# A change to a kernel

A Trainium2 kernel in raw Bass. Each change is traced through the code before it is run; then its result is given, and at the end why.

## The inputs

From the reference program:

~~~python
D_MODEL = 1024
BATCH = 1
SEQ = 128
DEPTH = 2
DEC_BATCH = 1
DEC_SEQ = 256
PAST_LEN = 128
GRID_W = 64
HEAD_DIM = 64
ATTN_SCALE = HEAD_DIM ** -0.5
H_A = 4
W_A = H_A * HEAD_DIM
RET_CHUNK = 64
GN_EPS = 1e-5
H_B = 6
KV_B = 2
W_B = H_B * HEAD_DIM
KV_W_B = KV_B * HEAD_DIM
WINDOW = 128
BAND_BLOCK = 128
ROPE_BASE = 10000.0
H_C = 6
W_C = H_C * HEAD_DIM
NA_ROWS = 8
NA_COLS = 16
NA_QBLK = 16
NA_KCOLS = 32
MIX_WIDTH = W_A + W_B + W_C
SPLIT_POINTS = (W_A, 2 * W_A, 3 * W_A, 4 * W_A, 4 * W_A + W_B, 4 * W_A + W_B + KV_W_B,
                4 * W_A + W_B + 2 * KV_W_B, 4 * W_A + W_B + 2 * KV_W_B + W_C,
                4 * W_A + W_B + 2 * KV_W_B + 2 * W_C)
IN_WIDTH = 4 * W_A + W_B + 2 * KV_W_B + 3 * W_C
N_EXPERTS = 64
TOP_K = 6
N_GROUPS = 8
TOPK_GROUPS = 4
D_EXPERT = 256
D_SHARED = 256
ROUTE_SCALE = 2.5
MOE_BLOCK = 128
ALPHA = (2 * DEPTH) ** 0.25
BETA = (8 * DEPTH) ** -0.25
LN_EPS = 1e-5
NEG_INF = -1e30
~~~

The reference program's inputs, by name, type and shape:

~~~text
x_prompt: float32 [1, 128, 1024]
x_sample: float32 [1, 256, 1024]
state_ret_fwd: float32 [1, 2, 4, 64, 64]
state_ret_bwd: float32 [1, 2, 4, 64, 64]
cache_win_k: float32 [1, 2, 2, 128, 64]
cache_win_v: float32 [1, 2, 2, 128, 64]
cache_na_k: float32 [1, 2, 6, 128, 64]
cache_na_v: float32 [1, 2, 6, 128, 64]
c: float32 [1, 1024]
c_ctx: float32 [1024]
w_in: float32 [2, 1024, 2816]
w_out: float32 [2, 1024, 1024]
ret_decay_fwd: float32 [2, 4]
ret_decay_bwd: float32 [2, 4]
ret_gn_g: float32 [2, 256]
ret_gn_b: float32 [2, 256]
win_sink: float32 [2, 6]
na_rpb: float32 [2, 6, 15, 31]
w_mod: float32 [2, 1024, 6144]
b_mod: float32 [2, 6144]
ln1_g: float32 [2, 1024]
ln1_b: float32 [2, 1024]
ln2_g: float32 [2, 1024]
ln2_b: float32 [2, 1024]
w_router: float32 [2, 1024, 64]
b_router: float32 [2, 64]
w_expert_gu: float32 [2, 64, 1024, 512]
w_expert_down: float32 [2, 64, 256, 1024]
w_shared_gu: float32 [2, 1024, 512]
w_shared_down: float32 [2, 256, 1024]
~~~

## The kernel

This version passes the check below. Parts that the changes do not touch are left out, as marked.

~~~python
import numpy as np
import concourse.bass as bass
from concourse import mybir
from contextlib import ExitStack
F32 = mybir.dt.float32
F32R = mybir.dt.float32r
I32 = mybir.dt.int32
ALU = mybir.AluOpType
ACT = mybir.ActivationFunctionType
AX = mybir.AxisListType
P = 128
DM = 1024
KD = DM // P
DEPTH = 2
TILES = 3
TOK = TILES * P
HD = 64
CH = 512
W_IN = 2816
QA, KA, VA, GA, QB, KB, VB, QC, KC, VC = 0, 256, 512, 768, 1024, 1408, 1536, 1664, 2048, 2432
H_A, H_B, H_C = 4, 6, 6
# ... lines 22 to 27 left out
E = 64
TOPK = 6
F = 256
# ... lines 31 to 33 left out
ND = 6
# ... lines 35 to 38 left out
    for _ in range(6):
# ... lines 40 to 54 left out
MODC = 6 * DM // CH
INC = (W_IN + CH - 1) // CH
OUTC = DM // CH
CHUNKS = MODC + INC + OUTC + 1
EARLY = 4
# ... lines 60 to 67 stand in the diff
    j = np.arange(P)[None, :]
# ... lines 69 to 82 left out
    c0 = np.clip(qc - 8, 0, 48)
# ... lines 84 to 91 left out
        pos = np.arange(P) + P * t
# ... lines 93 to 108 left out
    cap, row, col = np.zeros(P), np.zeros(P), np.zeros(P)
# ... lines 110 to 115 left out
    put("empty", np.tile([1.0 * FAR, 1.0 * FAR, 0.0], NCOL)[None, :])
# ... lines 117 to 125 stand in the diff
        names += [("sA", h, 0), ("sA", h, 1)]
    names += [("oA", h) for h in range(H_A)] + [("state",)]
    for g in range(12 + 1):
        if g < 12:
            names += [("s", g, i) for i in range(3)]
# ... lines 131 to 142 stand in the diff
    uses = [0] * 8
    out = {}
# ... lines 145 to 153 stand in the diff
    soft = [(m, t, h) for t in range(TILES) for m in "BC" for h in (0, 3)]
    with ExitStack() as ctx:
        begins = {}
        def sb(name, cols, dt=F32, rows=P):
# ... lines 158 to 160 left out
        def rounded(name, base, cols, at=0):
# ... lines 162 to 167 stand in the diff
        cst = sb("cst", NCONST)
        xmT = sb("xmT", KD * TOK)[:].rearrange("p (k t) -> p k t", k=KD)
        rows = sb("rows", DM)
        condT = sb("condT", KD * 2)[:].rearrange("p (k c) -> p k c", c=2)
        cmisc = sb("cmisc", 512)
        A = sb("arena_a", TILES * W_IN + 15 * TOK)
        B = sb("arena_b", 12288)
        psum = [ctx.enter_context(nc.psum_tensor(f"bank{i}", [P, 512], F32)) for i in range(8)]
# ... lines 176 to 178 left out
        class Carve:
            def __init__(self, base, at=0):
                self.base, self.at = base, at
            def __call__(self, n):
                self.at += n
                assert self.at <= self.base.shape[1], self.at
# ... lines 185 to 193 stand in the diff
        c = Carve(A, TILES * DM)
        xg = [c(DM), c(DM)]
        route_at = c.at
        xT = c(DM).rearrange("p (k t) -> p k t", k=KD)
# ... lines 198 to 205 left out
        rank = c(TILES * E).rearrange("p (t e) -> p t e", t=TILES)
# ... lines 207 to 216 stand in the diff
        sel = c(TILES * 66).rearrange("p (t e) -> p t e", t=TILES)
# ... lines 218 to 236 left out
        gn = c(2 * 256)
# ... lines 238 to 251 left out
        down = [c(2 * DM).rearrange("p (k n) -> p k n", k=2) for _ in range(ND - 2)] + down_a
        gateb = c(2 * DM).rearrange("p (c d) -> p c d", c=2)
        lnb = c(2 * DM).rearrange("p (r d) -> p r d", r=2)
        xmT_hi = rounded("xmT_hi", "xmT", KD * TOK).rearrange("p (k t) -> p k t", k=KD)
        xmT_lo = rounded("xmT_lo", "arena_b", KD * TOK, xmT_lo_at).rearrange("p (k t) -> p k t", k=KD)
# ... lines 257 to 269 left out
        c = Carve(cmisc)
        lg, dneg, small, zeta = c(8), c(8), c(80), c(8)
# ... lines 272 to 281 stand in the diff
                ("cst_loaded", "tokens_loaded", "cond_loaded", "cond_turned", "cond_done"))
            blk0 = c0.enter_context(nc.Block())
            @blk0.sync
            def _(sp):
# ... lines 286 to 288 left out
                sp.dma_start(cond[0:KD, :], a["c_ctx"].rearrange("(k p) -> k p", p=P)).then_inc(cond_loaded, 16)
# ... lines 290 to 293 left out
            def _(pe):
# ... lines 295 to 303 left out
        with ExitStack() as lctx:
            l = lctx.enter_context(nc.Fori(0, DEPTH))
            def at_layer(name):
                return a[name][bass.ds(l, 1)]
# ... lines 308 to 310 left out
            def sem(name):
                layer_sems.append(lctx.enter_context(nc.semaphore(name)))
                return layer_sems[-1]
            full = [sem(f"bank_full{i}") for i in range(8)]
            free = [sem(f"bank_free{i}") for i in range(8)]
            ring_ready = [sem(f"ring_ready{i}") for i in range(NG)]
# ... lines 317 to 328 stand in the diff
            pa_ready, zeta_ready, kz_ready = sem("pa_ready"), sem("zeta_ready"), sem("kz_ready")
            qx_raw, qx_ready, state_ready = sem("qx_raw"), sem("qx_ready"), sem("state_ready")
# ... lines 331 to 337 stand in the diff
                sem("table_empty"), sem("entries_ready"), sem("entries_sent"), sem("table_loaded"))
            ssilu_done, shid_ready, shT_ready = sem("ssilu_done"), sem("shid_ready"), sem("shT_ready")
            caches_stored, states_stored, experts_done = sem("caches_stored"), sem("states_stored"), sem("experts_done")
            back = [sem(f"rows_back{t}") for t in range(TILES)]
            x_pool, rows_summed, shift_ready, normal_ready, scaled_ready = (
                sem("x_pool"), sem("rows_summed"), sem("shift_ready"), sem("normal_ready"), sem("scaled_ready"))
            early_ready, mod_used = sem("early_ready"), sem("mod_used")
# ... lines 345 to 358 left out
                sem("xmT_hi_ready"), sem("win_hi_ready"), sem("win_lo_ready"), sem("win_used"))
            bctx = ExitStack()
            blk = bctx.enter_context(nc.Block())
            def done(eng, name):
                b, n = groups[name]
                eng.wait_ge(full[b], n + 1)
                return psum[b]
            def give(ins, name):
                ins.then_inc(free[groups[name][0]], 1)
# ... lines 368 to 388 left out
            back_in = [[(rr[0], 0, 4), (rr[1][:, 0:2, :], 4, 2)],
                       [(rr[2], 0, 4), (rr[3][:, 0:2, :], 4, 2)],
                       [(rr[1][:, 2:4, :], 0, 2), (rr[3][:, 2:4, :], 2, 2), (down[0], 4, 2)]]
            back_rows = [[dst[:, j, :] for dst, k0, n in back_in[t] for j in range(n)] for t in range(TILES)]
# ... lines 393 to 399 stand in the diff
                    else:
                        done(sp, last_use[n])
# ... lines 402 to 406 left out
                def load_mod(n, m):
                    g, s = m // CG, m % CG
                    src = at_layer("w_mod")[:, 2 * P * s:2 * P * (s + 1), CG * CH * g:CG * CH * (g + 1)]
# ... lines 410 to 428 stand in the diff
                        sp.dma_start(slots.rearrange("(p c) v -> p (c v)", c=NCOL), a["consts"][:, at:at + n]).then_inc(table_empty, 16)
# ... lines 430 to 474 left out
                load_chunk(CHUNKS - 1, at_layer("w_shared_gu").rearrange("a (p k) n -> p (a k) n", p=P))
# ... lines 476 to 481 stand in the diff
                                 ).then_inc(ring_ready[gu_slot(n)], 16)
# ... lines 483 to 497 stand in the diff
                done(sp, ("sy", 2, 1))
# ... lines 499 to 531 left out
            def _(pe):
                turn = iter(order)
                ident, flip, ones, before = const("ident"), const("flip"), const("ones"), const("before")
                def begin(name):
                    assert next(turn) == name, name
                    b, n = groups[name]
                    if n > 0:
                        pe.wait_ge(free[b], n)
                    return psum[b]
                def end(ins, name):
                    ins.then_inc(full[groups[name][0]], 1)
# ... lines 543 to 579 stand in the diff
                        ins = pe.matmul(bank[32 * j:32 * j + 2, :], condT[:, k, :], w[:, k % 2, CH * j:CH * j + CH],
                                        start=(k == 0), stop=False)
                    if k % 2 == 1:
                        ins.then_inc(mod_used, 1)
                    if k + 1 == KD:
                        for j in range(CG):
                            n = CG * g + j
                            r = BIAS_ROW + n // 2
                            ins = pe.matmul(bank[32 * j:32 * j + 2, :], ident[BIAS_ROW:BIAS_ROW + 6, r:r + 1].to_broadcast([6, 2]),
                                            rows[BIAS_ROW:BIAS_ROW + 6, CH * (n % 2):CH * (n % 2) + CH], start=False, stop=True)
                        end(ins, ("mod", g))
                def late_step(i):
# ... lines 592 to 597 left out
# ... lines 598 to 627 stand in the diff
                                pe.matmul(out, hi[:, k, :], win_hi[:, k, cols], start=(k == 0), stop=False)
# ... lines 629 to 747 left out
                for b, col in enumerate(y_cols):
                    bank = begin(("yT", b))
# ... lines 750 to 778 stand in the diff
# ... lines 779 to 899 left out
            def _(dve):
                steps = [0]
                def link(ins):
# ... lines 903 to 968 stand in the diff
                    if i % 2 == 0:
                        cols = min(CH, W_IN - CH * n)
                        bank = done(dve, ("h", n, t))
                        give(dve.tensor_copy(h[:, t, CH * n:CH * n + cols], bank[:, 0:cols]), ("h", n, t))
                        dve.wait_ge(free[groups[("h", n, t)][0]], groups[("h", n, t)][1] + 1)
                        dve.sem_inc(h_dve, 1)
# ... lines 975 to 1037 left out
                dve.tensor_scalar(var, var, 1.0 / HD, EPS, ALU.mult, ALU.add).then_inc(var_ready, 1)
                dve.wait_ge(root_ready, 1)
# ... lines 1040 to 1046 stand in the diff
                dve.tensor_tensor(h[:, :, QA:QA + 256], o2, h[:, :, GA:GA + 256], ALU.mult).then_inc(ya_written, 1)
# ... lines 1048 to 1080 left out
                def statistics(t, source):
                    c_ = 0 if t == 0 else 1
# ... lines 1083 to 1090 left out
                def scale_shift(which, t):
                    dve.wait_ge(lroot_ready, TILES * which + t + 1)
                    link(dve.reciprocal(rstd[:, t:t + 1], rstd[:, t:t + 1]))
                    dve.tensor_scalar(shift[:, t:t + 1], bnag[:, 2 * t:2 * t + 1], rstd[:, t:t + 1], -1.0, ALU.mult, ALU.mult).then_inc(shift_ready, 1)
                def norm(which, source):
                    for t in range(TILES):
                        statistics(t, source)
# ... lines 1098 to 1117 stand in the diff
                link(dve.tensor_tensor(sel[:, :, 0:E], score, small[:, 0:E].unsqueeze(1).to_broadcast([P, TILES, E]), ALU.add))
# ... lines 1119 to 1158 left out
                dve.sem_inc(free[groups[("rank",)][0]], 1)
# ... lines 1160 to 1179 left out
                dve.sem_inc(free[groups[("where",)][0]], 1)
# ... lines 1181 to 1195 left out
                dve.sem_inc(free[groups[("pos",)][0]], 1)
# ... lines 1197 to 1199 left out
                def shared_tail(t):
                    bank = done(dve, ("shT", t))
# ... lines 1202 to 1208 stand in the diff
                def take_slots():
# ... lines 1210 to 1218 left out
                    dve.sem_inc(free[groups[("sgu", t)][0]], 1)
# ... lines 1220 to 1269 left out
                def from_rows(t, z, g):
# ... lines 1271 to 1274 left out
                    for f in range(2):
                        cols = slice(CH * f, CH * f + CH)
# ... lines 1277 to 1289 stand in the diff
                    bank = done_late(i // CG)
                    if i >= 2:
                        act.wait_ge(stage_sent[n % 2], 16 * (i // 2))
# ... lines 1293 to 1307 stand in the diff
                            name = ("xT", 1, t, g)
# ... lines 1309 to 1311 left out
                            act.wait_ge(free[groups[name][0]], groups[name][1] + 1)
                            act.sem_inc(xmT_ready, 1)
                def high_win(n, j):
                    s, ks, cols = win_half(n, j)
                    if j == 0:
                        act.wait_ge(ring_ready[s], 16 * ((EARLY + n) // NG + 1))
# ... lines 1318 to 1321 left out
                    act.activation(win_hi[:, ks, cols], ring_view(s)[:, ks, cols], ACT.Copy).then_inc(win_hi_ready, 1)
                high_win(0, 0)
# ... lines 1324 to 1331 stand in the diff
                        high_win(n + 1, 0)
                    if i % 2 == 1:
                        cols = min(CH, W_IN - CH * n)
                        bank = done(act, ("h", n, t))
                        give(act.activation(h[:, t, CH * n:CH * n + cols], bank[:, 0:cols], ACT.Copy), ("h", n, t))
                        act.wait_ge(free[groups[("h", n, t)][0]], groups[("h", n, t)][1] + 1)
                        act.sem_inc(h_act, 1)
# ... lines 1339 to 1370 left out
                for g in range(len(soft) + 1):
# ... lines 1372 to 1379 left out
                    if g < len(soft):
# ... lines 1381 to 1395 left out
                        act.sem_inc(exp_done, 1)
# ... lines 1397 to 1400 left out
                for b in range(8):
                    bank = done(act, ("yT", b))
# ... lines 1403 to 1421 stand in the diff
                            act.wait_ge(lvar_ready, TILES * which + t + 1)
                            act.activation(rstd[:, t:t + 1], rstd[:, t:t + 1], ACT.Sqrt).then_inc(lroot_ready, 1)
                        if t:
                            s = t - 1
# ... lines 1426 to 1434 stand in the diff
                act.wait_ge(score_ready, 1)
                act.sem_inc(free[groups[("logit",)][0]], 1)
                for t in range(TILES):
                    bank = done(act, ("sgu", t))
                    act.activation(sg_s[t], bank[:, 0:F], ACT.Silu).then_inc(ssilu_done, 1)
# ... lines 1440 to 1468 left out
            def _(pool):
                def mask_bias(t):
                    pool.wait_ge(bias_loaded, 32 * H_C * (t + 1))
                    nm = const("na_mask").unsqueeze(1).to_broadcast([P, H_C, 256])
                    pool.tensor_tensor(nab, nab, nm, ALU.add).then_inc(bias_masked, 1)
                mask_bias(0)
                for hh in range(H_A):
# ... lines 1476 to 1478 left out
# ... lines 1479 to 1492 stand in the diff
# ... lines 1493 to 1523 left out
                with pool.If(pool.value_load(most[0:1, 0:1], min_val=0, max_val=TOK + P) > P):
# ... lines 1525 to 1527 left out
                    for q in range(PASSES):
                        with pool.Fori(0, E) as e:
# ... lines 1530 to 1537 left out
                            pool.sem_inc(over_seen, 1)
# ... lines 1539 to 1541 left out
# ... lines 1542 to 1548 stand in the diff
# ... lines 1549 to 1551 left out
        with ExitStack() as c1:
# ... lines 1553 to 1555 left out
            def _(sp):
# ... lines 1557 to 1578 left out
    for name, shape in OUTPUTS:
# ... lines 1580 to 1583 left out
~~~

## The check

Each version is built for the chip and then run in the instruction-level simulator with its race detector on. The run must end, and the outputs must be finite and agree with the reference within bounds. A version can fail by a data race, a semaphore race, a deadlock, NaN or inf, wrong values, a read of memory that it has not written, or a refusal by the build. The simulator fills memory that was never written with NaN and refuses most reads of bytes that still belong to an earlier tile. The race detector takes semaphore waits and drains, with what follows from them, as order. Queue order serves between TensorE's matmuls and transposes, except in the row-tile case below; on another engine it does not order a compute instruction's write after an earlier compute instruction's read, whatever the distance. It also counts as data races, when nothing orders them, two engines on one PSUM bank and 32-partition quadrant, reads included; two matmuls from different row tiles of one tiling mode into one bank and quadrant; and two Pool instructions in which different Q7 cores both read or both write the same 16 partitions, the cores being counted from each operand's start partition. A wait on an engine's compute instruction covers its earlier compute instructions. Most reads of SBUF or PSUM bytes last written under another tensor's name are refused, padding included.

## Change 1, to the kernel above

~~~diff
--- before.py
+++ after.py
@@ -60,8 +60,9 @@
 LATE = MODC - EARLY
 CG = 4
 MODG = MODC // CG
-LN_ROW, SMALL_ROW, BIAS_ROW, LATE_ROW, OUT_ROW = 0, 4, 32, 64, 96
+BIAS_ROW, OUT_ROW = 32, 96
 SINK, DEC = 64, 70
+G1, SH2, SC2, G2 = 2, 3, 4, 5
 CONSTS = {}
 def constants():
     p = np.arange(P)[:, None]
@@ -117,9 +118,7 @@
     return np.ascontiguousarray(np.concatenate(parts, 1))
 NCONST = constants().shape[1] - 3 * NCOL
 def psum_groups():
-    names = [("mod", 0), ("small",), ("gn",)]
-    names += [("m", 0, c, f, w) for c in range(2) for f in range(2) for w in range(2)]
-    names += [("xT", 0, t, g) for t in range(TILES) for g in range(2)]
+    names = [("xT", 0, t, g) for t in range(TILES) for g in range(2)] + [("modT",)]
     names += [("h", n, t) for n in range(INC) for t in range(TILES)]
     names += [("qkT", b) for b in range(15)] + [("kctxT", 0), ("kctxT", 1)]
     for h in range(H_A):
@@ -131,12 +130,10 @@
         if g:
             names += [("pT", g - 1, i) for i in range(3)] + [("pv", g - 1)]
     names += [("yT", b) for b in range(8)]
-    names += [("b", 0, r, f) for r in range(4) for f in range(2)]
-    names += [("y", n, t) for n in range(OUTC) for t in range(TILES)]
-    names += [("m", 1, c, f, w) for c in range(2) for f in range(2) for w in range(2)]
-    names += [("b", 1, r, f) for r in range(4) for f in range(2)]
-    names += [("xT", 1, t, g) for t in range(TILES) for g in range(2)]
-    names += [("logit",), ("pos",), ("rank",), ("where",)]
+    names += [("y", t, n) for t in range(TILES) for n in range(OUTC)]
+    names += [("xT", 1, t, g) for t in range(2) for g in range(2)] + [("logit",)]
+    names += [("xT", 1, 2, g) for g in range(2)]
+    names += [("pos",), ("rank",), ("where",)]
     names += [("sgu", t) for t in range(TILES)]
     for t in range(TILES):
         names += [("shT", t), ("sy", t, 0), ("sy", t, 1)]
@@ -145,9 +142,9 @@
     for n, name in enumerate(names):
         out[name] = (n % 7, uses[n % 7])
         uses[n % 7] += 1
-    for g in range(1, MODG):
-        out[("mod", g)] = (7, 4 * (g - 1))
-        uses[7] += 4
+    for g in range(MODG):
+        out[("mod", g)] = (7, uses[7])
+        uses[7] += CG if g else 1
     return out, names, uses
 def build(nc, a, o):
     groups, order, bank_uses = psum_groups()
@@ -162,6 +159,7 @@
             return nc.alloc_sbuf_tensor_at(name, [P, cols], F32R, offset=begins[base] + 4 * at)[:]
         scratch_x = nc.dram_tensor("scratch_x", (TOK, DM), F32, kind="Internal").ap()
         scratch_y = nc.dram_tensor("scratch_y", (TOK * TOPK, DM), F32, kind="Internal").ap()
+        mods = nc.dram_tensor("mods", (2, 6, DM), F32, kind="Internal").ap()
         slots = nc.dram_tensor("slots", (P * NCOL, 3), F32, kind="Internal").ap()
         ring = [sb(f"ring{i}", KD * CH) for i in range(NG)]
         x = sb("x", TILES * DM)[:].rearrange("p (t d) -> p t d", t=TILES)
@@ -185,9 +183,14 @@
                 return self.base[:, self.at - n:self.at]
         c = Carve(A)
         xm = c(TILES * DM).rearrange("p (t d) -> p t d", t=TILES)
+        xv = xm.rearrange("p t d -> p (t d)").rearrange("p (k t) -> p k t", k=KD)
         stage = [rows[OUT_ROW:OUT_ROW + 2, CH * i:CH * i + CH] for i in range(2)]
+        early = c(EARLY * CH)
         cond = c(P)
-        early = c(EARLY * CH)
+        c = Carve(A, TILES * DM)
+        gain2, add2 = (c(2 * DM).rearrange("p (c d) -> p c d", c=2) for _ in range(2))
+        scaled = c(DM)
+        xm2 = A[:, A.shape[1] - TILES * DM:].rearrange("p (t d) -> p t d", t=TILES)
         c = Carve(A)
         h = c(TILES * W_IN).rearrange("p (t d) -> p t d", t=TILES)
         qkT = c(15 * TOK).rearrange("p (b t) -> p b t", b=15)
@@ -207,10 +210,13 @@
         down_a = [c(2 * DM).rearrange("p (k n) -> p k n", k=2) for _ in range(2)]
         shared_at = c.at - 4 * DM
         c = Carve(A, shared_at)
-        sg_s, hid_s = [c(F) for _ in range(TILES)], [c(F) for _ in range(2)]
+        hid_s = [c(F) for _ in range(2)]
+        assert c.at <= A.shape[1] - TILES * DM
+        c = Carve(rows)
+        sg_s = [c(F) for _ in range(TILES)]
         shT = c(2 * P).rearrange("p (k t) -> p k t", k=2)
+        c = Carve(A, TILES * DM + 5 * DM)
         wr = c(KD * E).rearrange("p (k e) -> p k e", k=KD)
-        assert c.at <= shared_at + 2 * DM
         c = Carve(A, route_at)
         of_rank = c(TILES * TOPK * E).rearrange("p (t k e) -> p t k e", t=TILES, k=TOPK)
         picked = c(TILES * TOPK * E).rearrange("p (t k e) -> p t k e", t=TILES, k=TOPK)
@@ -272,10 +278,7 @@
         mx, neg, den, sinkx, sinke, recip = c(36), c(36), c(36), c(36), c(36), c(36)
         mean, var = c(12), c(12)
         bn, bnag, rstd, shift = c(12), c(2 * TILES), c(TILES), c(TILES)
-        mod_row = {"g1": LATE_ROW, "sh2": LATE_ROW + 2, "sc2": LATE_ROW + 4, "g2": LATE_ROW + 6}
-        def mod_dst(n):
-            r = LATE_ROW + 2 * (n // 2) - EARLY
-            return rows[r:r + 2, CH * (n % 2):CH * (n % 2) + CH]
+        modT = c(32).rearrange("p (j c) -> p j c", c=2)
         with ExitStack() as c0:
             cst_loaded, tokens_loaded, cond_loaded, cond_turned, cond_done = (
                 c0.enter_context(nc.semaphore(n)) for n in
@@ -317,12 +320,14 @@
             down_ready = [sem(f"down_ready{i}") for i in range(ND)]
             dve_step = sem("dve_step")
             stage_ready, stage_sent = sem("stage_ready"), [sem("stage_sent0"), sem("stage_sent1")]
-            rows_loaded, bmod_loaded = sem("rows_loaded"), sem("bmod_loaded")
+            small_loaded, gn_loaded, bmod_loaded = sem("small_loaded"), sem("gn_loaded"), sem("bmod_loaded")
+            norm_loaded, mod2_loaded = sem("norm_loaded"), sem("mod2_loaded")
+            xv_ready, scaled_done = (
+                sem("xv_ready"), sem("scaled_done"))
             xm_ready, xmT_ready = sem("xm_ready"), sem("xmT_ready")
             h_dve, h_act, rope_done, qkT_ready = sem("h_dve"), sem("h_act"), sem("rope_done"), sem("qkT_ready")
             ctx_loaded, kctxT_ready = sem("ctx_loaded"), sem("kctxT_ready")
             bias_loaded, bias_masked = sem("bias_loaded"), sem("bias_masked")
-            gn_ready = sem("gn_ready")
             dneg_ready, softplus_ready, lg_ready = sem("dneg_ready"), sem("softplus_ready"), sem("lg_ready")
             act_step = sem("act_step")
             decay_raw, decay_cut, decay_ready = sem("decay_raw"), sem("decay_cut"), sem("decay_ready")
@@ -331,7 +336,7 @@
             var_ready, root_ready, gate_ready, ya_written = sem("var_ready"), sem("root_ready"), sem("gate_ready"), sem("ya_written")
             neg_ready, sinkx_ready, exp_done = sem("neg_ready"), sem("sinkx_ready"), sem("exp_done")
             probT_ready, y_written, yT_ready = sem("probT_ready"), sem("y_written"), sem("yT_ready")
-            b_ready, x_ready, lvar_ready, lroot_ready = sem("b_ready"), sem("x_ready"), sem("lvar_ready"), sem("lroot_ready")
+            x_ready, lvar_ready, lroot_ready = sem("x_ready"), sem("lvar_ready"), sem("lroot_ready")
             wr_loaded, xm_saved, score_ready, mask_ready = sem("wr_loaded"), sem("xm_saved"), sem("score_ready"), sem("mask_ready")
             most_ready, xg_zeroed = sem("most_ready"), sem("xg_zeroed")
             table_empty, entries_ready, entries_sent, table_loaded = (
@@ -393,7 +398,7 @@
             @blk.sync
             def _(sp):
                 last_use = ([("mod", i) for i in range(EARLY)] + [("h", i, 2) for i in range(INC)] +
-                            [("mod", i) for i in range(EARLY, MODC)] + [("y", i, 2) for i in range(OUTC)] + [("sgu", 2)])
+                            [("mod", i) for i in range(EARLY, MODC)] + [("y", 2, i) for i in range(OUTC)] + [("sgu", 2)])
                 def emptied(n):
                     if last_use[n][0] == "mod":
                         sp.wait_ge(mod_used, last_use[n][1] + 1)
@@ -410,19 +415,19 @@
                     if n >= NG:
                         emptied(n - NG)
                     sp.dma_start(mod_view(n % NG), src.rearrange("a (k p) n -> p (a k) n", p=P)).then_inc(ring_ready[n % NG], 16)
+                def on_all(v):
+                    return bass.AP(v.tensor, v.offset, [[0, P], [1, v.shape[-1]]])
                 def chunks(name):
                     return at_layer(name).rearrange("a (k p) n -> p (a k) n", p=P)
                 for i in range(EARLY):
                     if i == 0:
                         sp.dma_start(rows[BIAS_ROW:BIAS_ROW + 6, :], at_layer("b_mod").rearrange("a (r d) -> (a r) d", r=6)
                                      ).then_inc(bmod_loaded, 16)
-                        for r, name in enumerate(("ln1_g", "ln1_b", "ln2_g", "ln2_b")):
-                            sp.dma_start(rows[LN_ROW + r:LN_ROW + r + 1, :], at_layer(name)).then_inc(rows_loaded, 16)
-                        at = 0
-                        for name, w in (("ret_gn_g", 256), ("ret_gn_b", 256), ("b_router", E), ("win_sink", H_B),
-                                        ("ret_decay_fwd", H_A), ("ret_decay_bwd", H_A)):
-                            sp.dma_start(rows[SMALL_ROW:SMALL_ROW + 1, at:at + w], at_layer(name)).then_inc(rows_loaded, 16)
-                            at += w
+                        for v, name in ((small[:, 0:E], "b_router"), (small[:, SINK:SINK + H_B], "win_sink"),
+                                        (small[:, DEC:DEC + H_A], "ret_decay_fwd"), (small[:, DEC + H_A:DEC + 2 * H_A], "ret_decay_bwd")):
+                            sp.dma_start(v, on_all(at_layer(name))).then_inc(small_loaded, 16)
+                        for v, name in ((gn[:, 0:256], "ret_gn_g"), (gn[:, 256:512], "ret_gn_b")):
+                            sp.dma_start(v, on_all(at_layer(name))).then_inc(gn_loaded, 16)
                     load_mod(i, i)
                     if i == 3:
                         at, n = CONSTS["empty"]
@@ -476,6 +481,17 @@
                 sp.wait_ge(yT_ready, 8)
                 sp.wait_ge(caches_stored, 64)
                 sp.wait_ge(states_stored, 32)
+                def load_norm(which, row):
+                    for i in range(2):
+                        sp.wait_ge(stage_sent[i], 16 * (LATE // 2))
+                    for i in range(2):
+                        sp.dma_start(gateb[:, i, :], on_all(mods[i:i + 1, row, :])).then_inc(norm_loaded, 16)
+                    for i, name in enumerate(("ln1_g", "ln1_b") if which == 0 else ("ln2_g", "ln2_b")):
+                        sp.dma_start(lnb[:, i, :], on_all(at_layer(name))).then_inc(norm_loaded, 16)
+                load_norm(0, G1)
+                for i in range(2):
+                    sp.dma_start(gain2[:, i, :], on_all(mods[i:i + 1, SC2, :])).then_inc(mod2_loaded, 16)
+                    sp.dma_start(add2[:, i, :], on_all(mods[i:i + 1, SH2, :])).then_inc(mod2_loaded, 16)
                 gu_v, dn_v = at_layer("w_expert_gu"), at_layer("w_expert_down")
                 def load_gu(n, e):
                     sp.dma_start(ring_view(gu_slot(n)), gu_v[:, bass.ds(e, 1)].rearrange("a b (p k) n -> p (a b k) n", p=P)
@@ -483,15 +499,19 @@
                 def load_down(n, e):
                     sp.dma_start(down[n % ND], dn_v[:, bass.ds(e, 1)].rearrange("a b (p k) n -> p (a b k) n", p=P)
                                  ).then_inc(down_ready[n % ND], 16)
-                sp.dma_start(down[ND - 1], at_layer("w_shared_down").rearrange("a (k p) n -> p (a k) n", p=P)).then_inc(down_ready[ND - 1], 16)
                 sp.dma_start(wr, at_layer("w_router").rearrange("a (p k) e -> p (a k) e", p=P)).then_inc(wr_loaded, 16)
                 for n in range(PRE - 1):
                     emptied(max(m for m in range(CHUNKS) if m % NG == gu_slot(n)))
                     load_gu(n, n)
                     load_down(n, n)
                 load_down(PRE - 1, PRE - 1)
-                sp.wait_ge(xm_ready, 2)
-                sp.dma_start(scratch_x.rearrange("(t p) d -> p t d", p=P), xm).then_inc(xm_saved, 16)
+                sp.wait_ge(xm_ready, TILES)
+                sp.dma_start(scratch_x.rearrange("(t p) d -> p t d", p=P), xm2).then_inc(xm_saved, 16)
+                sp.wait_ge(xm_saved, 16)
+                sp.wait_ge(xmT_ready, 4 * TILES)
+                sp.dma_start(down[ND - 1], at_layer("w_shared_down").rearrange("a (k p) n -> p (a k) n", p=P)).then_inc(down_ready[ND - 1], 16)
+                sp.wait_ge(x_pool, TILES)
+                load_norm(1, G2)
                 emptied(CHUNKS - 1)
                 load_gu(PRE - 1, PRE - 1)
                 sp.wait_ge(order_ready, 1)
@@ -543,37 +563,13 @@
                 def chunk(n):
                     pe.wait_ge(ring_ready[n % NG], 16 * (n // NG + 1))
                     return ring_view(n % NG)
-                def spread(name, row, c0, n, k=8):
-                    bank = begin(name)
-                    lo = LATE_ROW if row >= LATE_ROW else 0
-                    end(pe.matmul(bank[:, 0:n], ident[lo:lo + k, row:row + 1].to_broadcast([k, P]), rows[lo:lo + k, c0:c0 + n],
-                                  start=True, stop=True), name)
-                def spread_early():
-                    for c_ in range(2):
-                        for f in range(2):
-                            for w, at in enumerate((DM + CH * f, CH * f)):
-                                bank = begin(("m", 0, c_, f, w))
-                                end(pe.matmul(bank[:, :], ident[0:2, c_:c_ + 1].to_broadcast([2, P]), early[0:2, at:at + CH],
-                                              start=True, stop=True), ("m", 0, c_, f, w))
-                def spread_late():
-                    sc, sh = mod_row["sc2"], mod_row["sh2"]
-                    for c_ in range(2):
-                        for f in range(2):
-                            spread(("m", 1, c_, f, 0), sc + c_, CH * f, CH)
-                            spread(("m", 1, c_, f, 1), sh + c_, CH * f, CH)
-                def spread_norm(which):
-                    g = mod_row["g1"] if which == 0 else mod_row["g2"]
-                    for r, row in enumerate((g, g + 1, LN_ROW + 2 * which, LN_ROW + 2 * which + 1)):
-                        for f in range(2):
-                            spread(("b", which, r, f), row, CH * f, CH, 8 if r < 2 else SMALL_ROW)
-                def turn_x(which):
-                    for t in range(TILES):
-                        for g in range(2):
-                            name = ("xT", which, t, g)
-                            bank = begin(name)
-                            for k in range(4):
-                                ins = pe.transpose(bank[:, P * k:P * k + P], xm[:, t, P * (4 * g + k):P * (4 * g + k + 1)], ident)
-                            end(ins, name)
+                def turn_x(which, t, rows_of):
+                    for g in range(2):
+                        name = ("xT", which, t, g)
+                        bank = begin(name)
+                        for k in range(4):
+                            ins = pe.transpose(bank[:, P * k:P * k + P], rows_of[:, t, P * (4 * g + k):P * (4 * g + k + 1)], ident)
+                        end(ins, name)
                 def modulation(g, c_, k, bank):
                     w = mod_view(c_ % NG)
                     for j in range(CG):
@@ -598,30 +594,30 @@
                     c_ = EARLY + INC + CG * (g - 1) + k // 2
                     if k % 2 == 0:
                         chunk(c_)
-                    if k == 0 and g > 1:
-                        pe.wait_ge(free[7], CG * (g - 1))
+                    if k == 0:
+                        pe.wait_ge(free[7], 1 + CG * (g - 1))
                     modulation(g, c_, k, psum[7])
-                bank = begin(("mod", 0))
+                for t in range(TILES):
+                    turn_x(0, t, x)
                 for k in range(KD):
                     if k % 2 == 0:
                         chunk(k // 2)
                     if k + 1 == KD:
                         pe.wait_ge(bmod_loaded, 16)
-                    modulation(0, k // 2, k, bank)
-                pe.wait_ge(rows_loaded, 160)
-                spread(("small",), SMALL_ROW, 512, E + 14, SMALL_ROW + 1)
-                spread(("gn",), SMALL_ROW, 0, 512, SMALL_ROW + 1)
+                    modulation(0, k // 2, k, psum[7])
+                bank = begin(("modT",))
                 pe.wait_ge(early_ready, EARLY)
-                spread_early()
-                pe.wait_ge(xm_ready, 1)
-                turn_x(0)
-                pe.wait_ge(xmT_ready, 6)
+                for j in range(2 * KD):
+                    ins = pe.transpose(bank[:, 2 * j:2 * j + 2], early[0:2, P * j:P * j + P], ident[0:2, 0:2])
+                end(ins, ("modT",))
                 for n in range(INC):
                     banks = [begin(("h", n, t)) for t in range(TILES)]
                     for j in range(2):
                         s, ks, cols = win_half(n, j)
                         pe.wait_ge(win_lo_ready, 2 * n + j + 1)
                         for t in range(TILES):
+                            if n + j == 0:
+                                pe.wait_ge(xmT_ready, 2 * t + 2)
                             hi, lo = xmT_hi[:, :, P * t:P * t + P], xmT_lo[:, :, P * t:P * t + P]
                             out = banks[t][:, cols]
                             for k in range(4 * j, 4 * j + 4):
@@ -750,29 +746,30 @@
                     for t in range(TILES):
                         ins = pe.transpose(bank[:, P * t:P * t + P], h[:, t, col:col + P], ident)
                     end(ins, ("yT", b))
-                for s in range(2):
-                    pe.wait_ge(stage_sent[s], 16 * (LATE // 2))
-                spread_norm(0)
                 pe.wait_ge(yT_ready, 8)
-                for n in range(OUTC):
-                    for t in range(TILES):
+                for t in range(TILES):
+                    for n in range(OUTC):
                         w = chunk(MODC + INC + n)
-                        bank = begin(("y", n, t))
+                        bank = begin(("y", t, n))
                         for k in range(KD):
                             ins = pe.matmul(bank[:, :], xmT[:, k, P * t:P * t + P], w[:, k, :], start=(k == 0), stop=(k == KD - 1))
-                        end(ins, ("y", n, t))
-                spread_late()
-                spread_norm(1)
-                pe.wait_ge(xm_ready, 2)
-                turn_x(1)
-                pe.wait_ge(xmT_ready, 12)
-                pe.wait_ge(wr_loaded, 16)
-                bank = begin(("logit",))
-                for t in range(TILES):
+                        end(ins, ("y", t, n))
+                def logits(bank, t):
+                    pe.wait_ge(xmT_ready, 2 * TILES + 2 * t + 2)
                     for k in range(KD):
                         ins = pe.matmul(bank[:, E * t:E * t + E], xmT[:, k, P * t:P * t + P], wr[:, k, :],
                                         start=(k == 0), stop=(k == KD - 1))
-                end(ins, ("logit",))
+                    return ins
+                for t in range(2):
+                    pe.wait_ge(xm_ready, t + 1)
+                    turn_x(1, t, xm2)
+                pe.wait_ge(wr_loaded, 16)
+                bank = begin(("logit",))
+                logits(bank, 0)
+                pe.wait_ge(xm_ready, TILES)
+                turn_x(1, 2, xm2)
+                logits(bank, 1)
+                end(logits(bank, 2), ("logit",))
                 pe.wait_ge(mask_ready, 1)
                 bank = begin(("pos",))
                 for t in range(TILES):
@@ -903,66 +900,51 @@
                     steps[0] += 1
                     ins.then_inc(dve_step, 1)
                     dve.wait_ge(dve_step, steps[0])
-                bank = done(dve, ("mod", 0))
-                for n in range(EARLY):
-                    dve.tensor_copy(early[0:2, CH * n:CH * n + CH], bank[32 * n:32 * n + 2, :]).then_inc(early_ready, 1)
-                dve.wait_ge(early_ready, EARLY)
-                dve.sem_inc(free[groups[("mod", 0)][0]], 1)
-                bank = done(dve, ("small",))
-                link(dve.tensor_copy(small[:, 0:E + 14], bank[:, 0:E + 14]))
-                dve.sem_inc(free[groups[("small",)][0]], 1)
+                dve.wait_ge(small_loaded, 64)
                 dec = small[:, DEC:DEC + 8]
                 link(dve.tensor_scalar(dneg, dec, -1.0, None, ALU.mult))
                 dve.tensor_tensor(dneg, dneg, dec, ALU.min).then_inc(dneg_ready, 1)
                 dve.wait_ge(softplus_ready, 1)
                 link(dve.tensor_scalar(zeta, dec, 0.0, None, ALU.min))
                 dve.tensor_tensor(lg, zeta, lg, ALU.subtract).then_inc(lg_ready, 1)
-                def of_modulated(which, t, f):
-                    if not which:
-                        return xm[:, t, CH * f:CH * f + CH]
-                    return xm[:, t, :].rearrange("q (k p) -> q p k", k=KD)[:, CH // KD * f:CH // KD * (f + 1), :]
-                def as_modulated(which, v):
-                    return v.rearrange("q (p k) -> q p k", k=KD) if which else v
-                def modulate(which):
-                    for c_ in range(2):
-                        if which and c_ == 0:
-                            dve.wait_ge(x_pool, 1)
-                        if which and c_ == 1:
-                            dve.wait_ge(x_ready, 2)
-                        for f in range(2):
-                            bank = done(dve, ("m", which, c_, f, 0))
-                            cols = slice(CH * f, CH * f + CH)
-                            tiles = (0,) if c_ == 0 else (1, 2)
-                            for t in tiles:
-                                ins = dve.scalar_tensor_tensor(out=of_modulated(which, t, f), in0=as_modulated(which, bank[:, :]), scalar=1.0,
-                                                               in1=as_modulated(which, x[:, t, cols]), op0=ALU.add, op1=ALU.mult)
-                            give(ins, ("m", which, c_, f, 0))
-                            bank = done(dve, ("m", which, c_, f, 1))
-                            dve.wait_ge(free[groups[("m", which, c_, f, 0)][0]], groups[("m", which, c_, f, 0)][1] + 1)
-                            for t in tiles:
-                                ins = dve.tensor_tensor(of_modulated(which, t, f), of_modulated(which, t, f), as_modulated(which, bank[:, :]), ALU.add)
-                            give(ins, ("m", which, c_, f, 1))
-                    name = ("m", which, 1, 1, 1)
-                    dve.wait_ge(free[groups[name][0]], groups[name][1] + 1)
-                    dve.sem_inc(xm_ready, 1)
-                modulate(0)
+                bank = done(dve, ("mod", 0))
+                for n in range(EARLY):
+                    dve.tensor_copy(early[0:2, CH * n:CH * n + CH], bank[32 * n:32 * n + 2, :]).then_inc(early_ready, 1)
+                dve.wait_ge(early_ready, EARLY)
+                dve.sem_inc(free[7], 1)
+                bank = done(dve, ("modT",))
+                link(dve.tensor_copy(modT[:, 0:KD, :], bank[:, 0:2 * KD].rearrange("p (j c) -> p j c", c=2)))
+                link(dve.tensor_scalar(modT[:, KD:2 * KD, :], bank[:, 2 * KD:4 * KD].rearrange("p (j c) -> p j c", c=2), 1.0, None, ALU.add))
+                dve.sem_inc(free[groups[("modT",)][0]], 1)
                 def low_win(n, j):
                     s, ks, cols = win_half(n, j)
                     dve.wait_ge(win_hi_ready, 2 * n + j + 1)
                     dve.tensor_tensor(w_lo[s][:, ks, cols], ring_view(s)[:, ks, cols], win_hi[:, ks, cols].bitcast(F32), ALU.subtract
                                       ).then_inc(win_lo_ready, 1)
+                def modulate_turned(t, g):
+                    name = ("xT", 0, t, g)
+                    bank = done(dve, name)
+                    c_ = 0 if t == 0 else 1
+                    for k in range(4 * g, 4 * g + 4):
+                        ins = dve.tensor_scalar(xv[:, k, P * t:P * t + P], bank[:, P * (k - 4 * g):P * (k - 4 * g) + P],
+                                                modT[:, KD + k, c_:c_ + 1], modT[:, k, c_:c_ + 1], ALU.mult, ALU.add)
+                    give(ins, name)
+                    dve.wait_ge(free[groups[name][0]], groups[name][1] + 1)
+                    dve.sem_inc(xv_ready, 1)
+                def low_x(t, g):
+                    at = (slice(4 * g, 4 * g + 4), slice(P * t, P * t + P))
+                    dve.wait_ge(xmT_hi_ready, 2 * t + g + 1)
+                    dve.tensor_tensor(xmT_lo[:, at[0], at[1]], xv[:, at[0], at[1]], xmT_hi[:, at[0], at[1]].bitcast(F32), ALU.subtract
+                                      ).then_inc(xmT_ready, 1)
+                halves = [(t, g) for t in range(TILES) for g in range(2)]
+                modulate_turned(*halves[0])
                 low_win(0, 0)
+                modulate_turned(*halves[1])
                 low_win(0, 1)
-                for t in range(TILES):
-                    for g in range(2):
-                        name = ("xT", 0, t, g)
-                        dve.wait_ge(xmT_hi_ready, 2 * t + g + 1)
-                        bank = done(dve, name)
-                        at = (slice(4 * g, 4 * g + 4), slice(P * t, P * t + P))
-                        give(dve.tensor_tensor(xmT_lo[:, at[0], at[1]], bank[:, :].rearrange("p (k t) -> p k t", k=4),
-                                               xmT_hi[:, at[0], at[1]].bitcast(F32), ALU.subtract), name)
-                        dve.wait_ge(free[groups[name][0]], groups[name][1] + 1)
-                        dve.sem_inc(xmT_ready, 1)
+                for i, half in enumerate(halves):
+                    if i + 2 < len(halves):
+                        modulate_turned(*halves[i + 2])
+                    low_x(*half)
                 for i, (n, t) in enumerate(HG):
                     if t == 0 and n + 1 < INC:
                         low_win(n + 1, 0)
@@ -1040,7 +1022,7 @@
                 link(dve.reciprocal(var, var))
                 link(dve.tensor_tensor(ov, ov, var.unsqueeze(2).to_broadcast([P, 12, HD]), ALU.mult))
                 o2 = oA.rearrange("p t h d -> p t (h d)")
-                dve.wait_ge(gn_ready, 1)
+                dve.wait_ge(gn_loaded, 32)
                 link(dve.tensor_tensor(o2, o2, gn[:, 0:256].unsqueeze(1).to_broadcast([P, TILES, 256]), ALU.mult))
                 link(dve.tensor_tensor(o2, o2, gn[:, 256:512].unsqueeze(1).to_broadcast([P, TILES, 256]), ALU.add))
                 dve.wait_ge(gate_ready, 1)
@@ -1098,20 +1080,28 @@
                         if t:
                             scale_shift(which, t - 1)
                     scale_shift(which, TILES - 1)
-                    for t in range(1, TILES):
-                        dve.wait_ge(normal_ready, TILES * which + t + 1)
-                        link(dve.tensor_tensor(xm[:, t, :], xm[:, t, :], lnb[:, 0, :], ALU.mult))
-                        dve.tensor_tensor(x[:, t, :], xm[:, t, :], lnb[:, 1, :], ALU.add).then_inc(x_ready, 1)
                 dve.wait_ge(caches_stored, 64)
-                dve.wait_ge(b_ready, 8)
+                dve.wait_ge(norm_loaded, 64)
+                dve.wait_ge(mod2_loaded, 64)
+                for c_ in range(2):
+                    link(dve.scalar_tensor_tensor(out=scaled, in0=gain2[:, c_, :], scalar=1.0, in1=lnb[:, 1, :], op0=ALU.add, op1=ALU.mult))
+                    dve.tensor_tensor(add2[:, c_, :], add2[:, c_, :], scaled, ALU.add)
+                    link(dve.scalar_tensor_tensor(out=gain2[:, c_, :], in0=gain2[:, c_, :], scalar=1.0, in1=lnb[:, 0, :], op0=ALU.add, op1=ALU.mult))
                 def from_psum(t, z, g):
                     for n in range(OUTC):
-                        bank = done(dve, ("y", n, t))
+                        bank = done(dve, ("y", t, n))
                         cols = slice(CH * n, CH * n + CH)
                         link(dve.tensor_tensor(z[:, cols], bank[:, :], g[:, cols], ALU.mult))
-                        dve.sem_inc(free[groups[("y", n, t)][0]], 1)
+                        dve.sem_inc(free[groups[("y", t, n)][0]], 1)
                 norm(0, from_psum)
-                modulate(1)
+                for t in range(TILES):
+                    c_ = 0 if t == 0 else 1
+                    dve.wait_ge(normal_ready, t + 1)
+                    dve.tensor_tensor(scaled, xm[:, t, :], gain2[:, c_, :], ALU.mult).then_inc(scaled_done, 1)
+                    dve.wait_ge(scaled_done, t + 1)
+                    dve.tensor_tensor(xm2[:, t, :].rearrange("q (k p) -> q p k", k=KD), scaled.rearrange("q (p k) -> q p k", k=KD),
+                                      add2[:, c_, :].rearrange("q (p k) -> q p k", k=KD), ALU.add).then_inc(xm_ready, 1)
+                    dve.wait_ge(xm_ready, t + 1)
                 link(dve.memset(sel[:, :, E:E + 2], BIG))
                 link(dve.memset(grp[:, :, 8:12], BIG))
                 dve.wait_ge(score_ready, 1)
@@ -1202,7 +1192,7 @@
                     link(dve.tensor_copy(shT, bank[:, 0:2 * P].rearrange("p (k t) -> p k t", k=2)))
                     dve.sem_inc(free[groups[("shT", t)][0]], 1)
                     dve.sem_inc(shT_ready, 1)
-                    dve.wait_ge(xm_saved, 16)
+                    dve.wait_ge(x_pool, TILES)
                     for f in range(2):
                         bank = done(dve, ("sy", t, f))
                         give(dve.tensor_copy(xm[:, t, CH * f:CH * f + CH], bank[:, :]), ("sy", t, f))
@@ -1277,13 +1267,18 @@
                         ins = dve.tensor_tensor(z[:, cols], z[:, cols], psum[2 * t + f][:, :], ALU.add)
                     link(ins)
                     link(dve.tensor_tensor(z, z, g, ALU.mult))
+                dve.wait_ge(norm_loaded, 128)
                 norm(1, from_rows)
-                dve.wait_ge(x_ready, 4)
-                dve.wait_ge(x_pool, 2)
+                for t in range(1, TILES):
+                    dve.wait_ge(normal_ready, TILES + t + 1)
+                    link(dve.tensor_tensor(xm[:, t, :], xm[:, t, :], lnb[:, 0, :], ALU.mult))
+                    dve.tensor_tensor(x[:, t, :], xm[:, t, :], lnb[:, 1, :], ALU.add).then_inc(x_ready, 1)
+                dve.wait_ge(x_ready, 2)
+                dve.wait_ge(x_pool, TILES + 1)
             @blk.scalar
             def _(act):
                 def done_late(g):
-                    act.wait_ge(full[7], g + 1)
+                    act.wait_ge(full[7], g + 2)
                     return psum[7]
                 def late_rows(i):
                     n, j = EARLY + i, i % CG
@@ -1293,15 +1288,11 @@
                     act.activation(stage[n % 2], bank[32 * j:32 * j + 2, :], ACT.Copy).then_inc(stage_ready, 1)
                     act.wait_ge(stage_ready, i + 1)
                     act.sem_inc(free[7], 1)
-                    act.dma_start(mod_dst(n), stage[n % 2]).then_inc(stage_sent[n % 2], 16)
+                    act.dma_start(mods[:, n // 2, CH * (n % 2):CH * (n % 2) + CH], stage[n % 2]).then_inc(stage_sent[n % 2], 16)
                 act.wait_ge(dneg_ready, 1)
                 act.activation(lg, dneg, ACT.Exp).then_inc(act_step, 1)
                 act.wait_ge(act_step, 1)
                 act.activation(lg, lg, ACT.Ln, bias=1.0).then_inc(softplus_ready, 1)
-                bank = done(act, ("gn",))
-                give(act.activation(gn, bank[:, :], ACT.Copy), ("gn",))
-                act.wait_ge(free[groups[("gn",)][0]], groups[("gn",)][1] + 1)
-                act.sem_inc(gn_ready, 1)
                 def turned():
                     for t in range(TILES):
                         for g in range(2):
@@ -1324,8 +1315,8 @@
                 high_win(0, 1)
                 for t in range(TILES):
                     for g in range(2):
-                        bank = done(act, ("xT", 0, t, g))
-                        act.activation(xmT_hi[:, 4 * g:4 * g + 4, P * t:P * t + P], bank[:, :].rearrange("p (k t) -> p k t", k=4),
+                        act.wait_ge(xv_ready, 2 * t + g + 1)
+                        act.activation(xmT_hi[:, 4 * g:4 * g + 4, P * t:P * t + P], xv[:, 4 * g:4 * g + 4, P * t:P * t + P],
                                        ACT.Copy).then_inc(xmT_hi_ready, 1)
                 for i, (n, t) in enumerate(HG):
                     if t == 0 and n + 1 < INC:
@@ -1403,19 +1394,6 @@
                     give(act.activation(xmT[:, b, :], bank[:, 0:TOK], ACT.Copy), ("yT", b))
                     act.wait_ge(free[groups[("yT", b)][0]], groups[("yT", b)][1] + 1)
                     act.sem_inc(yT_ready, 1)
-                def norm_rows(which):
-                    if which:
-                        act.wait_ge(x_ready, 2)
-                        act.wait_ge(x_pool, 1)
-                    else:
-                        act.wait_ge(states_stored, 32)
-                    for r in range(4):
-                        for f in range(2):
-                            bank = done(act, ("b", which, r, f))
-                            dst = (gateb[:, r, :] if r < 2 else lnb[:, r - 2, :])[:, CH * f:CH * f + CH]
-                            give(act.activation(dst, bank[:, :], ACT.Copy), ("b", which, r, f))
-                            act.wait_ge(free[groups[("b", which, r, f)][0]], groups[("b", which, r, f)][1] + 1)
-                            act.sem_inc(b_ready, 1)
                 def norm(which):
                     for t in range(TILES + 1):
                         if t < TILES:
@@ -1426,9 +1404,7 @@
                             act.wait_ge(shift_ready, TILES * which + t)
                             act.activation(xm[:, s, :], xm[:, s, :], ACT.Identity, scale=rstd[:, s:s + 1], bias=shift[:, s:s + 1]
                                            ).then_inc(normal_ready, 1)
-                norm_rows(0)
                 norm(0)
-                norm_rows(1)
                 turned()
                 bank = done(act, ("logit",))
                 act.activation(score, bank[:, 0:TILES * E].rearrange("p (t e) -> p t e", t=TILES), ACT.Sigmoid).then_inc(score_ready, 1)
@@ -1479,14 +1455,12 @@
                     pool.affine_select(out=decay_b, in_=decay_b, compare_op=ALU.is_ge, fill=0.0, base=P,
                                        pattern=[[-1, TOK]], channel_multiplier=1).then_inc(decay_cut, 1)
                 mask_bias(1)
-                def gains(which):
-                    pool.wait_ge(normal_ready, TILES * which + 1)
-                    pool.tensor_tensor(xm[:, 0, :], xm[:, 0, :], lnb[:, 0, :], ALU.mult).then_inc(scaled_ready, 1)
-                    pool.wait_ge(scaled_ready, which + 1)
-                    pool.tensor_tensor(x[:, 0, :], xm[:, 0, :], lnb[:, 1, :], ALU.add).then_inc(x_pool, 1)
-                gains(0)
-                pool.wait_ge(yT_ready, 8)
-                pool.wait_ge(caches_stored, 64)
+                for t in range(TILES):
+                    pool.wait_ge(scaled_done, t + 1)
+                    pool.tensor_tensor(xm[:, t, :], xm[:, t, :], lnb[:, 0, :], ALU.mult).then_inc(scaled_ready, 1)
+                    pool.wait_ge(scaled_ready, t + 1)
+                    pool.tensor_tensor(x[:, t, :], xm[:, t, :], lnb[:, 1, :], ALU.add).then_inc(x_pool, 1)
+                pool.wait_ge(xm_ready, TILES)
                 pool.memset(xg[0], 0.0).then_inc(xg_zeroed, 1)
                 pool.memset(xg[1], 0.0).then_inc(xg_zeroed, 1)
                 pool.wait_ge(xg_zeroed, 2)
@@ -1542,7 +1516,10 @@
                             pool.sem_inc(over_turn, 1)
                     pool.nop()
                 pool.sem_inc(experts_done, 1)
-                gains(1)
+                pool.wait_ge(normal_ready, TILES + 1)
+                pool.tensor_tensor(xm[:, 0, :], xm[:, 0, :], lnb[:, 0, :], ALU.mult).then_inc(scaled_ready, 1)
+                pool.wait_ge(scaled_ready, TILES + 1)
+                pool.tensor_tensor(x[:, 0, :], xm[:, 0, :], lnb[:, 1, :], ALU.add).then_inc(x_pool, 1)
             bctx.close()
             numbers = sorted(x.num for x in layer_sems)
             assert numbers == list(range(numbers[0], numbers[-1] + 1))
~~~

### Trace

1. Hunks in order.
   - Constants: row names dropped; G1, SH2, SC2, G2 = 2..5.
   - `psum_groups`: six `xT 0` groups, then `modT`; `y` is tile-major; `logit` sits before `xT 1 2`; all `mod` groups are on bank 7.
   - DRAM `mods` (2,6,1024) is added. Arena A gets `xv`, moved `early`/`cond`, `gain2`, `add2`, `scaled`, `xm2`, moved `wr`. `sg_s` and `shT` move to `rows`; `modT` goes into `cmisc`.
   - Semaphores: `small_loaded`, `gn_loaded`, `norm_loaded`, `mod2_loaded`, `xv_ready`, `scaled_done` in; `rows_loaded`, `gn_ready`, `b_ready` out.
   - SP: broadcast loads, `load_norm`, later shared-down load. PE: spreads removed, x turned first, `modT` transposes, interleaved logits.
   - DVE: modulation after the turn, folded second modulation. ACT: stage goes to `mods`, `norm_rows` removed. Pool: all three gains.

2. Group order. PE issues `xT 0` ×6 (banks 0..5), bank 7 without `begin`, `modT` (bank 6), then h(0,0..2) on banks 0,1,2 with use number 1. Later come y(t,n), xT(1,0), xT(1,1), logit, xT(1,2), pos. Both agree with the names list, so `next(turn) == name` holds.

3. Bank 7 counts. MODC = 12 and MODG = 3. Uses are g0 → 0, g1 → 1, g2 → 5, end 9. The late waits are `1 + CG * (g - 1)` = 1, then 5; DVE gives 1 and ACT gives 4 per group. ACT waits `full[7]` at g + 2 = 2 and 3. DVE waits for 1. All agree. Nothing printed contradicts `uses[7]` = 9.

4. Sizes in columns. A = 8448 + 5760 = 14208. `early` is 3072..5120, `cond` 5120..5248. `gain2` is 3072..5120, `add2` 5120..7168, `scaled` 7168..8192, `wr` 8192..8704, `xm2` 11136..14208. `rows`: 768 + 256 = 1024, exactly full. `cmisc`: 104 + 216 + 24 + 24 + 32 = 400 of 512.

5. First phase. DVE waits `small_loaded` 64, four DMAs of 16. The softplus exchange with ACT is unchanged. `early` is copied and `early_ready` 4 releases PE, which transposes [2,128] slices with `ident[0:2, 0:2]` into 16 column pairs, 32 fp32 of bank 6. `modT` columns 0..7 hold shift and 8..15 hold scale + 1, each copy under `link`. `modulate_turned` takes two fp32 [P,1] scalars and one PSUM input, which is legal on the Vector engine. The Trainium skill warns that a same-engine scalar read without a semaphore is stale; the two `link` waits answer that.

6. Can h overwrite `xv` before it is read? h(0,1) starts at column 2816, inside `xv`. PE waits `xmT_ready` 2, 4, 6 only for j = 0, and the groups end in j = 1. PE therefore passed `xmT_ready` 6 first, and that needs every `low_x`, which needs every `xmT_hi`. The overwrite comes after all readers.

7. Progress of the trio. DVE modulates half 0, `low_win(0,0)`, half 1, `low_win(0,1)`, then half i+2 ahead of `low_x` i. ACT does its high windows, then waits `xv_ready` 1..6. Half 0 is ready before ACT needs it; i = 5 modulates nothing and waits `xmT_hi_ready` 6. There is no cycle. `dve.wait_ge(free...)` stands before each `xv_ready` increment, so `low_x` reads landed data.

8. `mods`. ACT writes `mods[:, n // 2, ...]` for n = 4..11, rows 2..5, matching G1..G2. SP waits both `stage_sent` at 64 = 4 × 16, the full totals. ACT's DMAs and SP's are not ordered by queue, but these full semaphore counts order them. The reads finish before DVE passes `norm_loaded` 128 and `mod2_loaded` 64, so the next layer cannot overwrite them early.

9. `on_all` builds an access with step 0 over 128 rows and unit step over the width. Repeating a DMA source is allowed. For layer tensors it carries `v.offset` of a slice by the loop value; whether that holds the runtime part is builder behaviour not shown. `gn` is now DMA-loaded at the block start, and its reader waits `gn_loaded` 32.

10. `load_norm(0, G1)` targets `gateb`/`lnb` in arena B after `yT_ready` 8, caches and states. Those are the waits the removed ACT copy had. `gain2` and `add2` overlie h, whose transposes are complete at `yT_ready` 8 and whose cache stores are waited.

11. Folding. `scaled` = (sc+1)·b; `add2` += `scaled`; linked `gain2` = (sc+1)·g. The next trip rewrites `scaled`: the add is unlinked, but the later `link` waits on an instruction behind it, which covers it. The result xn·gain2 + add2 equals (xn·g + b)(1 + sc) + sh.

12. Second modulation, t = 0, 1, 2. DVE waits `normal_ready` t+1, writes `scaled`, waits `scaled_done`, writes `xm2`, waits `xm_ready`. Pool changes `xm[:, t]` in place only after `scaled_done` t+1, then writes x. `xg` zeroing over `gain2` waits `xm_ready` 3. The permutation of `xm2` is the old one, so `wr` still fits. `xm2` overlies qkT, whose PE readers precede yT.

13. Second turn. PE waits `xm_ready` 1, 2, 3. ACT overwrites `xmT` tile 0, but `xm_ready` 1 follows norm of all tiles, hence all y matmuls. Logits wait 8, 10, 12; six low and six turned increments give 12. Transposes between logit parts go to other banks, so the open bank's bits are untouched.

14. Does the early `memset(sel...)` or `grp` hit `wr`? `sel` = 5120 + 2304 = 7424..7622, over `scaled`, whose last read was waited by `xm_ready` 3, and below `wr`. The place of `grp` is left out; 570 columns remain before 8192.

15. Shared down: down[5] can overlie `xm2`. SP waits `xm_saved` 16 and `xmT_ready` 12 first, so both readers are done. down[4] formerly held `sg_s`, so the prefetch already had to avoid it. `load_norm(1, G2)` waits `x_pool` 3: Pool has read `lnb`, DVE has read `gateb`. `norm(1)` waits `norm_loaded` 128.

16. `sg_s` in `rows`: the bias rows were read by PE before the logits; the stage DMAs ended before `norm_loaded` 64, which ACT reaches through `lvar_ready`. `shared_tail` writes `xm` after `x_pool` 3. `x_ready` totals 2, `x_pool` totals 4, as awaited.

17. Tile-major y: a chunk's last use is ("y", 2, i), as `last_use` says. The six y groups sit on distinct banks, freed earlier by yT copies. SP reaches its `xm_ready` wait without holding anything PE needs: `wr` and both norm loads precede it.

18. No fault follows from the printed lines. The riskiest new access is `xm2` beneath down[5], closed by `sp.wait_ge(xmT_ready, 4 * TILES)` after the `xm_saved` wait. The remaining risk lies in the unseen `grp` placement and the dynamic offset in `on_all`. The forecast is a pass.

Verdict before the run: it passes the check (chance of passing: 77 in 100).

### Result

The version passed the check. It also gave the right result on a Trainium2 chip.

## Why change 1 passed

A near version failed with a data race:

~~~text
RaceCondition: Single-core race (core 0)
WRITE(arena_a) without proper synchronization with prior op READ(arena_a) which is PE instruction #1031, but this WRITE is only synchronized with PE instructions through #1023. The current op is SDMA packets on HWDGE queue of SP (qSPDynamicHW) engines 0,1,2,3,4,5,6,7,8,9,10,11,12,13,14,15 (#91 on engine 0).
Prior Instruction I-3337 :  PE Matmult out=[dt.float32@bank0_set+384:[[512, 128], [1, 128]]] in=[dt.float32@cst_set:[[2365, 128], [1, 128]], dt.float32@arena_a_set+12032:[[14208, 128], [1, 128]]] start_tensor_calc=True stop_tensor_calc=True is_transpose=True tile_size=(128, 128) tile_position=(0, 0)  update:S[bank_full0]++1
[cut]
~~~

From that version to this one:

~~~diff
--- before.py
+++ after.py
@@ -509,4 +509,5 @@
                 sp.dma_start(scratch_x.rearrange("(t p) d -> p t d", p=P), xm2).then_inc(xm_saved, 16)
                 sp.wait_ge(xm_saved, 16)
+                sp.wait_ge(xmT_ready, 4 * TILES)
                 sp.dma_start(down[ND - 1], at_layer("w_shared_down").rearrange("a (k p) n -> p (a k) n", p=P)).then_inc(down_ready[ND - 1], 16)
                 sp.wait_ge(x_pool, TILES)
~~~

The riskiest move is `xm2`, now the last 3072 columns of `arena_a` (11136 to 14207), under the shared down weights that SP later loads into `down[ND - 1]`. Three kinds of reader or writer must finish first. `sp.wait_ge(xm_ready, TILES)` covers DVE's writes and `sp.wait_ge(xm_saved, 16)` covers the DMA that saves the rows. PE's transposes are covered only by `sp.wait_ge(xmT_ready, 4 * TILES)`. ACT raises that count after taking a bank that PE has marked full, and 12 is six increments from `low_x` plus six from `turned()`.

The near version lacks that line. Its message names a write by SP's DMA queue and transpose I-3337, which reads column 12032 = 11136 + 896, into bank column 384. That is tile 0, k = 7, the last transpose of `turn_x(1, 0, xm2)`. The DMA was ordered only through PE instruction #1023, and the read is #1031: eight later, likely the eight transposes of tile 0.

The deciding rule is in the check and the message: a write needs a wait or an explicit drain, or what follows from them, that covers another engine's earlier read. `xm_ready` and `xm_saved` say nothing of PE's reads of `xm2`.

The trace in hindsight. The forecast was right. Step 15 decided it: it gives the two waits that cover both readers of `xm2`, and the near run confirms that the second wait is needed.

Step 10 is false in "Those are the waits the removed ACT copy had": apart from its bank waits, the removed `norm_rows(0)` waited only `act.wait_ge(states_stored, 32)`. ACT raised `yT_ready` itself, and `caches_stored` was waited by DVE and Pool. SP's present waits still cover the load.

Step 17 is wrong in "both norm loads precede it" if that means the two `load_norm` calls: only `load_norm(0, G1)` and the `gain2`/`add2` loads stand before `sp.wait_ge(xm_ready, TILES)`. `load_norm(1, G2)` stands after it, behind `sp.wait_ge(x_pool, TILES)`, as step 15 says. Its data is first needed in `norm(1)`, so the step's conclusion stands.

The pass settles, for the check, the runtime offset in `on_all` (step 9) and the place of `grp` (step 14), both of which rested on left-out lines or builder behaviour. Step 15's prefetch of down[4] also rested on unseen lines.

To carry over. When a buffer moves under the target of a later DMA, list every reader of it, including PE transposes, and match each to a wait by the issuing queue; a wait on the buffer's writers or on another DMA's read does not cover them.
